# A change to a kernel

A Trainium2 kernel in raw Bass. Each change is traced through the code before it is run; then its result is given, and at the end why.

## The inputs

From the reference program:

~~~python
D_MODEL = 1024
BATCH = 1
SEQ = 256
DEPTH = 2
N_HEADS = 16
HEAD_DIM = D_MODEL // N_HEADS
N_MIXERS = 2
GRID_W = 64
NA_ROWS = 8
NA_COLS = 16
DIL_GROUPS = ((128, 1), (512, 4), (2048, 16))
N_GROUPS = len(DIL_GROUPS)
BAND_BLOCK = 128
D_FF = -(-8 * D_MODEL // (3 * 256)) * 256
RMS_EPS = 1e-6
NEG_INF = -1e30
N_A_LAYERS = (DEPTH + 1) // 2
N_B_LAYERS = DEPTH // 2
D_MIX = D_MODEL
GROUP_W = D_MIX // 4
HEAD_DIM_2 = 64
GLA_HEADS = GROUP_W // HEAD_DIM_2
GLA_GATE_RANK = 16
GLA_GATE_NORMALIZER = 16.0
GLA_CHUNK = 64
FOX_HEADS = GROUP_W // HEAD_DIM_2
FOX_BLOCK = 128
SSM_HEADS = GROUP_W // HEAD_DIM_2
SSM_HEAD_DIM = HEAD_DIM_2
SSM_GROUPS = 2
SSM_STATE = 128
SSM_CONV = 4
SSM_CHUNK = 128
SSM_XBC = GROUP_W + 2 * SSM_GROUPS * SSM_STATE
SC_GROUPS = 4
SC_CONV = 3
D_FF_2 = 2816
EPS = 1e-6
GLA_COLS = 4 * GROUP_W + GLA_GATE_RANK
FOX_COLS = 3 * GROUP_W + FOX_HEADS
SSM_COLS = GROUP_W + SSM_XBC + SSM_HEADS
SC_COLS = 3 * GROUP_W
_drawn_inputs = setup_inputs
def setup_inputs(seed=0):
    out = dict(first_inputs(seed))
    for name, value in second_inputs(seed + 1).items():
        if name != "x":
            out[name + "_2"] = value
    return out
def setup_inputs(seed=0):
    import zlib
    import numpy as np
    out = dict(_drawn_inputs(seed))
    spreads = {}
    factors = {'norm_ffn_post': 2.782,
     'ffn1_norm_2': 8.0,
     'mix_norm_2': 3.292,
     'gla_b_gate_2': 6.726,
     'gla_norm_2': 28.487,
     'fox_b_forget_2': 14.021,
     'fox_q_norm_2': 8.0,
     'fox_k_norm_2': 8.0,
     'fox_out_norm_2': 53.327,
     'ssm_conv_b_2': 19.191,
     'ssm_D_2': 26.72,
     'ssm_norm_2': 54.885,
     'sc_out_norm_2': 57.078,
     'ffn2_norm_2': 8.0}
    for name, (base, spread) in spreads.items():
        noise = np.random.default_rng([zlib.crc32(name.encode()), seed]).standard_normal(out[name].shape)
        drawn = base * np.exp(spread * noise) if base else spread * noise
        out[name] = jnp.asarray(drawn.astype(out[name].dtype))
    for name, factor in factors.items():
        out[name] = (out[name] * factor).astype(out[name].dtype)
    return out
~~~

## The kernel

This version passes the check below. Parts that the changes do not touch are left out, as marked.

~~~python
from contextlib import ExitStack
import numpy as np
from concourse import mybir
F32 = mybir.dt.float32
FR = mybir.dt.float32r
U32 = mybir.dt.uint32
ALU = mybir.AluOpType
ACT = mybir.ActivationFunctionType
AX = mybir.AxisListType
D = 1024
S = 256
FF = 2816
NF = FF // 128
NK = 8
# ... lines 15 to 98 left out
    def up(self, *names):
        self.n += self.by
        for name in names:
            self.at[name if isinstance(name, tuple) else (name,)] = self.n
        return self.sem, self.by
    def of(self, *name):
        return self.sem, self.at[name] if self.known else 1
class Line:
    def __init__(self, on):
        self.on = on
        self.passed = {}
    def wait_ge(self, sem, n):
        if self.passed.get(sem.name, 0) < n:
            self.passed[sem.name] = n
            self.on.wait_ge(sem, n)
# ... lines 114 to 127 left out
def build(nc, w_all, x_in, w_gu, cst, dist, prm, post, rpb, out):
    ctx = ExitStack()
    with ctx:
# ... lines 131 to 149 left out
        def arena(specs):
            c = ExitStack()
            made = {}
            with c:
                for name, shape, dt in specs:
                    made[name] = c.enter_context(nc.sbuf_tensor(name, shape, dt))
            return made
        att = [("pA0", [128, 512], F32), ("pA1", [128, 512], F32), ("tA0", [128, 512], F32), ("tA1", [128, 512], F32)]
        def att_of(tag):
            return [(tag + n, s, d) for n, s, d in att]
        AN = arena(att_of("n") + [("nV", [128, 4, D], F32), ("nq", [128, 4, 512], F32),
                                  ("nB", [128, NH * 256], F32), ("nrb", [128, 2, S], F32),
# ... lines 162 to 174 stand in the diff
                    ("fgb", [128, D], F32), ("ftm", [128, 2, D], F32), ("fsj", [128, 2, D], F32),
                    ("fth", [128, 2, 512], F32)])
        AH = arena([("hce", [128, 6, S], F32), ("hqa", [128, 2, S], F32), ("hg3", [128, 512], F32),
                    ("hg4", [128, 512], F32)] + att_of("h") +
# ... lines 179 to 196 left out
        P = [ctx.enter_context(nc.psum_tensor(f"P{i}", [128, 512], F32)) for i in range(8)]
# ... lines 198 to 205 left out
        mm, tx, ta, th = (signal(n) for n in ("pe_proj", "pe_turn", "pe_att", "pe_mix"))
        hi, ax, aa, af, ah = (signal(n) for n in ("act_wh", "act_x", "act_att", "act_ffn", "act_mix"))
        lo, vx, va, vf, vh = (signal(n) for n in ("dve_wl", "dve_x", "dve_att", "dve_ffn", "dve_mix"))
# ... lines 209 to 223 left out
        ident = cst_("ident", 128)
# ... lines 225 to 238 left out
        def toks(t):
            return slice(t * 128, t * 128 + 128)
# ... lines 241 to 246 left out
        def natural(ap):
            return ap.rearrange("p (r c) -> p r c", r=4)
        def columns(ap):
            return ap.rearrange("p (c r) -> p r c", r=4)
        def xbank(s, t, q):
            return 6 * (1 - t) + q if s == 0 else (6, 3)[q] if s == 3 else 6 + (q if s <= 4 else t)
        def qbank(n):
# ... lines 254 to 259 stand in the diff
            if s == 7:
                return ((0, 2), (1, 3), (7, 6), (4, 5))[j % 4] if j < NF - 1 else (1, 0)
            return (((7, 3), (5, 6), (0, 1), (2, 4)) if s in TOK_FIRST else ((0, 3), (1, 4), (7, 6), (2, 5)))[j % 4]
        SQJ = {0: AN["nV"][:, 1:3, :], 1: AN["nV"][:, 0:2, :], 2: AF["fsj"], 3: AD["dsj"], 5: AF["fsj"], 6: H["hxn"], 8: AF["fsj"],
# ... lines 264 to 268 left out
        NPA, NTA = ([AN[n + str(h)] for h in range(2)] for n in ("npA", "ntA"))
        DPA, DTA = ([AD[n + str(h)] for h in range(2)] for n in ("dpA", "dtA"))
        def sp_program(e):
# ... lines 272 to 278 left out
            def gain_row(s, gb):
                if s:
                    q.wait_ge(*mm.of("half", s - 1, 1, 1))
                    q.wait_ge(*vx.of("lo", s, 1, 7))
                    q.wait_ge(*ax.of("sq", s, 1, 1))
# ... lines 284 to 287 left out
            q.on.dma_start(nx[:, 1, :], placed(1, slice(0, D))).then_inc(*s_x[1][0].up(0))
# ... lines 289 to 291 left out
            for m in range(RAW, len(PL)):
                fetch(m)
                if RAW <= m < RAW + 4:
                    i = m - RAW
                    n = slice(i * 4 * 256, (i + 1) * 4 * 256)
                    q.on.dma_start(AN["nB"][:, n], rpb[:, n]).then_inc(*s_rpb[i].up(0))
# ... lines 298 to 303 left out
                if m == BASE[2] + 5:
                    q.wait_ge(*mm.of("half", 1, 1, 1))
                    q.wait_ge(*vx.of("lo", 2, 1, 7))
                    q.wait_ge(*ax.of("sq", 2, 1, 1))
                    q.on.dma_start(AD["dgb"][:, 0:768], dist).then_inc(*s_dist.up(0))
# ... lines 309 to 314 left out
            for h in range(2):
                for t in range(2):
                    q.wait_ge(*vx.of("x", 9, h, t))
                    q.on.dma_start(out[0, toks(t), halfs(h)], xs[:, t, halfs(h)]).then_inc(*s_out[t][h].up(0))
# ... lines 319 to 322 left out
        def pe_program(e):
            t_ = Line(e)
            held = {}
            def claim(b):
                for sig, *name in held.pop(b, ()):
                    t_.wait_ge(*sig.of(*name))
            def mul(o, l, r, start, stop):
                return t_.on.matmul(o, l, r, start=start, stop=stop, skip_group_check=True)
# ... lines 331 to 345 left out
            def feat(s, m, b, c0=0, c1=8, between=None):
# ... lines 347 to 352 left out
                for j in range(n):
                    o = P[b][:, j * S:(j + 1) * S]
                    for c in range(c0, c1):
                        for t in range(2):
                            t_.wait_ge(*ax.of("hi", s, t, c))
# ... lines 358 to 368 left out
            def beside(s, m, banks, c0=0, c1=8, low_first=False):
                h4 = wh[m % RING][:, :].rearrange("p (j c n) -> p j c n", j=2, c=NK)
                l4 = wl[m % RING][:, :].rearrange("p (j c n) -> p j c n", j=2, c=NK)
                def high(j, start, end):
# ... lines 373 to 376 left out
                    for c in range(c0, c1):
                        for t in range(2):
                            t_.wait_ge(*ax.of("hi", s, t, c))
# ... lines 380 to 397 left out
            def couple(s, m, banks, sig, names, between=None):
                h4 = wh[m % RING][:, :].rearrange("p (j c n) -> p j c n", j=2, c=NK)
                l4 = wl[m % RING][:, :].rearrange("p (j c n) -> p j c n", j=2, c=NK)
                for j, b in enumerate(banks):
                    claim(b)
                    t_.wait_ge(*hi.of(m))
                    for c in range(NK):
                        for t in range(2):
                            t_.wait_ge(*ax.of("hi", s, t, c))
# ... lines 407 to 432 left out
            def block(s, m, i, c, t, banks, names=(), perm=False):
# ... lines 434 to 440 left out
                else:
                    t_.wait_ge(*ax.of("hi", s, t, c))
# ... lines 443 to 478 left out
            def gates_first(s):
                m = BASE[s]
                place = [(0, 0), (0, 4), (1, 0), (1, 4)]
                banks = ((0, 1), (2, 4))
                def part(p, t):
                    g, c0 = place[p]
                    for i in range(4):
                        names = [("tok", s, g, t)] if p % 2 and i == 3 else []
                        if t and i == 3:
                            names.append(("piece", m + p))
                        block(s, m + p, i, c0 + i, t, (banks[g][t],), names)
                        if t == 0:
                            border(s, 4 * p + i)
# ... lines 492 to 543 left out
            def ffn(s):
# ... lines 545 to 557 left out
                def after(i, t):
# ... lines 559 to 563 left out
                    elif s < 9:
# ... lines 565 to 567 left out
                        if t == 1 and i == 41:
                            turn(s + 1, 0, 1)
                half(s, m + NF, DOWN, lambda c: (AF["fhh"][:, c, :], AF["fhl"][:, c, :]),
# ... lines 571 to 613 stand in the diff
                if t == 1 and i == 15:
                    turn(s + 1, 0, 1)
            def opnd_att(s):
                oh, ol = (AN["noh"], AN["nol"]) if s == 0 else (AD["doh"], AD["dol"])
                return lambda c: (oh[:, c, :], ol[:, c, :])
            def warm(b, n):
                for i in range(n):
                    t_.on.transpose(P[b][:, 0:128], ident, ident)
            def values_start(banks):
                def high(m, i, t):
                    c = 2 * m + i
                    t_.wait_ge(*ax.of("hi", 0, t, c))
# ... lines 626 to 652 left out
                for part in (high, low):
                    for i in range(2):
                        for t in range(2):
                            part(1, i, t)
            def na():
# ... lines 658 to 664 left out
                    tok(0, m, 2 * m, banks)
                for i in range(4):
                    held[2 + i] = [(aa, "V", 0, i)]
# ... lines 668 to 689 stand in the diff
                     dbanks(0), 2, after)
# ... lines 691 to 713 stand in the diff
                V_ = AD["dV"]
                if t == 0:
                    claim(b)
                t_.wait_ge(*aa.of("V", 2, 2, 3))
                t_.wait_ge(*va.of("V", 2, 2, 1))
                for y in range(2):
# ... lines 720 to 731 stand in the diff
                t_.wait_ge(*s_cst.of(0))
                b0 = BASE[2]
                banks = ((0, 1), (2, 4))
                values_first(2, banks)
                for i in range(4):
                    held[banks[i // 2][i % 2]] = [(aa, "V", 2, 0, i)]
                factors(2, 3)
                for z in (1, 2):
                    banks = ((6, 7), (3, 5)) if z == 1 else ((2, 4), (0, 1))
                    for m in range(4):
                        tok(2, b0 + 4 * z + m, 2 * m, banks, None, True)
                        if z == 1 and m == 0:
                            claim(0)
                            t_.wait_ge(*vx.of("rbp", 2))
                            for t in range(2):
                                k = mul(P[0][:, t:t + 1], AD["drb"][0:1, toks(t)], one[0:1, :], True, True)
                            k.then_inc(*tx.up(("rr", 2)))
                            held[0] = [(vx, "rr", 2)]
                    for i in range(4):
                        held[banks[i // 2][i % 2]] = [(aa if i >= 2 else va, "V", 2, z, i)]
                for f in range(8):
# ... lines 753 to 780 stand in the diff
                    output_border(2, i, t)
                half(2, b0 + 36, LAST, opnd_att(2), lambda c: (ax.of("oh", 2, c), vx.of("ol", 2, c)),
                     dbanks(2), 2, after)
            def hybrid(s):
# ... lines 785 to 894 left out
                def probs(f):
                    for i, b in enumerate(((3, 4), (2, 3))[f]):
                        h = 2 * f + i
                        claim(b)
                        t_.wait_ge(*ah.of("e", s, h))
                        for c in range(3):
                            k = t_.on.transpose(P[b][:, toks(c)], H["hpA" + str(i)][:, toks(c)], ident)
                        k.then_inc(*th.up(("t", s, h)))
                        held[b] = [(vh if i else ah, "c", s, h)]
                def values(f):
# ... lines 905 to 907 left out
                    for i in range(2):
                        h, tA, o = 2 * f + i, H["htA" + str(i)], P[b][:, toks(i)]
# ... lines 910 to 1045 left out
        def act_program(e):
# ... lines 1047 to 1067 left out
            def enter(s):
                a.wait_ge(*mm.of("half", s - 1, 1, 1))
                a.wait_ge(*vx.of("lo", s, 1, 7))
                for h in range(2):
                    for t in range(2):
                        a.wait_ge(*ax.of("sq", s, h, t))
            def turn(s, t, q):
# ... lines 1075 to 1077 left out
                for j in range(4):
                    c = 4 * q + j
                    a.on.activation(xh[:, c, toks(t)], P[b][:, toks(j)], ACT.Identity, bias=0.0,
                                    scale=par(name, l, c)).then_inc(*ax.up(("hi", s, t, c)))
            def squares(s, h, t):
                a.wait_ge(*(s_x[t][h * (1 - t)].of(0) if s == 0 else vx.of("x", s - 1, h, t)))
                a.on.activation(SQJ[s][:, t, halfs(h)], (xs if s else nx)[:, t, halfs(h)], ACT.Square, bias=0.0, scale=1.0,
                                accum_out=ss[:, 2 * h + t:2 * h + t + 1]).then_inc(*ax.up(("sq", s, h, t)))
            def root(dst, src, sig, ready, *name):
# ... lines 1087 to 1089 left out
                a.on.activation(dst, dst, ACT.Exp, bias=0.0, scale=-0.5).then_inc(*sig.up(name))
# ... lines 1091 to 1102 left out
            def post_squares(s, h, t, banks):
                a.wait_ge(*mm.of("half", s, h, t))
                a.on.activation(SQJ[s + 1][:, t, halfs(h)], P[banks[2 * h + t]][:, :], ACT.Square, bias=0.0,
                                scale=rr_[:, t:t + 1] if s in FFNS else 1.0,
                                accum_out=ss[:, 8 + 2 * h + t:9 + 2 * h + t]).then_inc(*ax.up(("psq", s, h, t)))
# ... lines 1108 to 1151 left out
            def ffn(s):
# ... lines 1153 to 1161 left out
                def aside(j, z):
# ... lines 1163 to 1165 left out
                    a.on.activation(AF["ft"][:, z, :], P[fbanks(s, j)[z]][:, S:2 * S],
                                    ACT.Copy).then_inc(*af.up(("side", s, j, z)))
                for j in range(j0, NF):
# ... lines 1169 to 1180 left out
                    a.on.activation(AF["fhh"][:, j, :], fh[:, j % 3, :], ACT.Copy).then_inc(*af.up(("hh", s, j)))
# ... lines 1182 to 1193 left out
            def exp(s, i, pA, sm, rows, scale):
# ... lines 1195 to 1197 left out
                for z, (c0, w) in enumerate(rows):
                    n = a.on.activation(pA[:, c0:c0 + w], pA[:, c0:c0 + w], ACT.Exp, bias=sm[:, i % 4, 2 + z:3 + z],
                                        scale=scale, accum_out=sm[:, i % 4, 4 + z:5 + z])
                n.then_inc(*ah.up(("e", s, i)))
            def turned_probs(s, i, tA, bank, w):
# ... lines 1203 to 1205 left out
                a.on.activation(tA[:, 0:w], P[bank][:, 0:w], ACT.Copy).then_inc(*ah.up(("c", s, i)))
            def exps(s, n, pA, sm, rows, scale):
                for h in range(2):
                    a.wait_ge(*va.of("m", s, n, h))
                    if n >= 2:
# ... lines 1211 to 1228 stand in the diff
                    a.wait_ge(*ta.of("s", 0, f - 4))
                a.on.activation(AN["nq"][:, f % 4, j * S:(j + 1) * S], P[qbank(2 * f + j)][:, S:2 * S],
                                ACT.Copy).then_inc(*aa.up(("side", 0, f, j)))
            def side_dil(f, z, j):
                a.wait_ge(*mm.of("part", BASE[2] + 12 + 3 * f + z, j))
                if f >= 2:
                    a.wait_ge(*ta.of("s", 2, 2 * f - 3))
                o = AD["dq"][:, (f % 2) * 3 + z, j * S:(j + 1) * S]
                i = P[qbank(2 * (3 * f + z) + j)][:, S:2 * S]
                if z or j == 0:
                    o, i = near(o), far(i)
                a.on.activation(o, i, ACT.Copy).then_inc(*aa.up(("side", 2, f, z, j)))
            def out_dil(f):
# ... lines 1242 to 1252 stand in the diff
                for i in range(16):
                    if i % 4 == 0:
                        ahead(min(m + i // 4 + 2, BASE[s + 1] - 1))
                    attend(i)
                post_end(s, dbanks(s))
            def na():
# ... lines 1259 to 1269 left out
                a.wait_ge(*mm.of("piece", 3))
                for i in range(4):
                    a.on.activation(AN["nV"][:, i // 2 * 3, halfs(i % 2)], P[2 + i][:, :], ACT.Identity, bias=0.0,
# ... lines 1273 to 1295 stand in the diff
                b0 = BASE[2]
                a.wait_ge(*s_cst.of(0))
                ahead(b0 + 5)
                enter(2)
                for z in range(3):
# ... lines 1301 to 1309 left out
                    for i in (range(2, 4) if z else range(4)):
                        t, hf, b = i // 2, i % 2, banks[i]
                        if z == 0:
                            k = a.on.activation(AD["dV"][:, 0, t, halfs(hf)], P[b][:, :], ACT.Identity, bias=0.0,
                                                scale=rr_[:, t:t + 1])
                        else:
                            for c in range(2):
                                p, o = slice(64 * c, 64 * c + 64), 64 * ((c + z - 1) % 2)
                                k = a.on.activation(AD["dV"][o:o + 64, 1 + c, t, halfs(hf)], P[b][p, :], ACT.Identity, bias=0.0,
                                                    scale=rp_[p, t:t + 1])
                        k.then_inc(*aa.up(("V", 2, z, i)))
                for f in range(8):
# ... lines 1322 to 1348 stand in the diff
                        out_dil(7)
                drain(2, b0 + 36, attend)
            def hybrid(s):
# ... lines 1352 to 1363 left out
                def flush(c):
# ... lines 1365 to 1369 left out
                    for j in range(2):
                        n = a.on.activation(YOP[c][0][:, j * S:(j + 1) * S], P[b][:, j * S:(j + 1) * S], ACT.Identity,
                                            bias=0.0, scale=par(names[c], l, j))
                    n.then_inc(*ah.up(("yh", s, c)))
                def side(dst, m, banks, z):
                    for j, b in enumerate(banks):
                        a.wait_ge(*mm.of("part", m, j))
                        a.on.activation(dst[:, j, :], P[b][:, S:2 * S], ACT.Copy).then_inc(*ah.up(("side", s, z, j)))
                def probs(h):
                    k = str(h % 2)
                    exp(s, h, H["hpA" + k], H["hsmA"], ((0, 128), (128, 256)), 1.0)
# ... lines 1381 to 1388 left out
                a.on.activation(H["hex"][0:24, :], P[6][32:56, 0:S], ACT.Copy).then_inc(*ah.up(("hex", s)))
                ahead(m + 4)
                a.wait_ge(*th.of("ext", s))
                a.on.activation(flat(H["hext"][:, :, :]), P[7][:, 0:48], ACT.Copy).then_inc(*ah.up(("ext", s)))
# ... lines 1393 to 1395 left out
                a.on.activation(sm[:, 32:48], sm[:, 16:32], ACT.Exp, bias=0.0, scale=-1.0).then_inc(*ah.up(("ze", s)))
                a.wait_ge(*ah.of("ze", s))
                a.on.activation(sm[:, 32:48], sm[:, 32:48], ACT.Ln, bias=one, scale=1.0).then_inc(*ah.up(("zl", s)))
                a.on.activation(sm[:, 112:116], par("ssm_A_log_2", l, 0, 4), ACT.Exp).then_inc(*ah.up(("ea", s)))
# ... lines 1400 to 1420 left out
                a.on.activation(Xs[:, :], P[1][:, :], ACT.Copy).then_inc(*ah.up(("xs", s)))
                a.wait_ge(*th.of("bt", s))
                a.on.activation(Bt_[:, :], P[2][:, 0:256], ACT.Copy).then_inc(*ah.up(("bt", s)))
                root(sm[:, 80:96], nw[:, 2, 0:16], ah, gh.of("v", s, "qk"), "root", s, "qk")
                a.wait_ge(*vh.of("nacs", s))
                a.on.activation(eac, nacs, ACT.Exp, bias=0.0, scale=-1.0).then_inc(*ah.up(("eac", s)))
                a.wait_ge(*vh.of("den", s))
                a.on.activation(den, den, ACT.Exp).then_inc(*ah.up(("den", s)))
                a.wait_ge(*th.of("nF", s))
                a.on.activation(NFR, P[3][:, 0:256], ACT.Copy).then_inc(*ah.up(("nF", s)))
                ahead(m + 9)
                a.wait_ge(*vh.of("lsum", s, 0))
                a.on.activation(LS[:, halfs(0)], LS[:, halfs(0)], ACT.Exp).then_inc(*ah.up(("ls", s, 0)))
                a.wait_ge(*th.of("gu", s))
                for f in range(2):
                    n = a.on.activation(g1[:, f * S:(f + 1) * S], P[1][:, f * S:(f + 1) * S], ACT.Identity,
                                        bias=par("gla_b_gate_2", l, f), scale=1.0)
                n.then_inc(*ah.up(("g1", s)))
                a.wait_ge(*vh.of("lsum", s, 1))
                a.on.activation(LS[:, halfs(1)], LS[:, halfs(1)], ACT.Exp).then_inc(*ah.up(("ls", s, 1)))
# ... lines 1441 to 1443 left out
                a.on.activation(ST[:, :], P[4][:, 0:256], ACT.Copy).then_inc(*ah.up(("st", s)))
                a.wait_ge(*ah.of("g2a", s))
                a.on.activation(g2[:, :], g2[:, :], ACT.Exp, bias=0.0, scale=-1.0).then_inc(*ah.up(("g2e", s)))
                a.wait_ge(*ah.of("g2e", s))
                a.on.activation(g2[:, :], g2[:, :], ACT.Ln, bias=one, scale=1.0).then_inc(*ah.up(("g2l", s)))
# ... lines 1449 to 1455 left out
                a.on.activation(g3[:, :], g2[:, :], ACT.Exp, bias=0.0, scale=1.0 / 16).then_inc(*ah.up(("e3", s)))
                a.on.activation(g4[:, :], g2[:, :], ACT.Exp, bias=0.0, scale=-1.0 / 16).then_inc(*ah.up(("e4", s)))
# ... lines 1458 to 1460 left out
                a.on.activation(g5[:, :], g5[:, :], ACT.Exp, bias=0.0, scale=1.0 / 16).then_inc(*ah.up(("e5", s)))
# ... lines 1462 to 1470 left out
                a.on.activation(g1[:, :], P[1][:, :], ACT.Copy).then_inc(*ah.up(("ket", s)))
# ... lines 1472 to 1488 left out
                for f in range(2):
                    for hb in range(2):
                        p0, c0 = 64 * hb, f * 128 + 64 * hb
# ... lines 1492 to 1537 left out
        def dve_program(e):
# ... lines 1539 to 1614 left out
            def post_first(s, t, gb, tmp, banks):
                v.wait_ge(*ax.of("psq", s, 0, t))
# ... lines 1617 to 1619 left out
            def post_tile(s, t, gb, tmp, banks):
                vv, qq, dst = nw[:, 1, t:t + 1], nw[:, 1, 16 + t:17 + t], ss[:, 14 + t:15 + t]
                v.wait_ge(*ax.of("psq", s, 1, t))
# ... lines 1623 to 1626 left out
                v.wait_ge(*ax.of("proot", s, t))
# ... lines 1628 to 1747 left out
            def turned_probs(s, i, tA, bank, w):
# ... lines 1749 to 1751 left out
                v.on.tensor_copy(tA[:, 0:w], P[bank][:, 0:w]).then_inc(*vh.up(("c", s, i)))
# ... lines 1753 to 1757 left out
                v.on.tensor_tensor(o, grp(psum, nr), bc(sm[:, i % 4, 6:6 + nr], 64),
                                   ALU.mult).then_inc(*vh.up(("o", s, i)))
            def both_scores(s, n, pA, sm, rows, bias, scale):
# ... lines 1761 to 1771 stand in the diff
                    v.on.tensor_scalar(sm[:, q, 2:2 + nr], sm[:, q, 0:nr], -scale, None, ALU.mult).then_inc(*va.up(("m", s, n, h)))
            def shares(s, n, pA, sm, rows):
                nr = len(rows)
                for h in range(2):
                    q = n % 2 * 2 + h
                    v.wait_ge(*aa.of("e", s, n, h))
# ... lines 1778 to 1784 stand in the diff
                def bias(h, z):
                    at = (2 * p + h) * 256 + 128 * z
                    return AN["nB"][:, at:at + 128]
                both_scores(0, p, NPA, AN["nsmA"], ((0, 128), (128, 128)), bias, 1.0)
            def shares_na(p):
                shares(0, p, NPA, AN["nsmA"], ((0, 128), (128, 128)))
            def scores_dil(n):
                v.wait_ge(*ga.of(n // 2 * 2 + 1))
                both_scores(2, n, DPA, AD["dsmA"], ((0, 384),),
                            lambda h, z: AD["dB"][:, n // 2 % 2 * 2 + h, n % 2 * 384:n % 2 * 384 + 384], 0.125)
            def shares_dil(n):
# ... lines 1796 to 1802 stand in the diff
                v.on.tensor_tensor(far(AD["dol"][:, f, :]), near(P[6][:, 0:S]), far(AD["doh"][:, f, :].bitcast(F32)),
                                   ALU.subtract).then_inc(*vx.up(("ol", 2, f)))
            def drain(s, m, attend, gb, tmp):
                for i in range(16):
# ... lines 1807 to 1809 left out
                    elif i % 4 == 0:
                        ahead(min(m + i // 4 + 2, BASE[s + 1] - 1))
                post_end(s, gb, tmp, dbanks(s))
            def na():
# ... lines 1814 to 1825 left out
                v.on.tensor_copy(rq[:, 1, :], rb[:, :]).then_inc(*va.up(("rq", 0)))
                def part(f, j):
                    o = AN["nq"][:, f % 4, j * S:(j + 1) * S]
                    v.wait_ge(*aa.of("side", 0, f, j))
                    v.wait_ge(*mm.of("part", 4 + f, j))
                    v.on.tensor_tensor(o, P[qbank(2 * f + j)][:, 0:S], o, ALU.add).then_inc(*va.up(("sum", 0, f, j)))
                    v.wait_ge(*va.of("rq", 0))
                    v.wait_ge(*va.of("sum", 0, f, j))
                    v.on.tensor_tensor(o, o, rq[:, j, :], ALU.mult).then_inc(*va.up(("q", 0, f) if j else ("q0", 0, f)))
                part(0, 0)
                part(0, 1)
# ... lines 1837 to 1859 stand in the diff
                b0 = BASE[2]
                v.wait_ge(*s_cst.of(0))
# ... lines 1862 to 1866 left out
                v.on.tensor_copy(near(AD["drb"][:, :]), far(rb[:, :])).then_inc(*vx.up(("rbp", 2)))
                v.wait_ge(*tx.of("rr", 2))
                v.on.tensor_copy(rp_[:, :], P[0][:, 0:2]).then_inc(*vx.up(("rr", 2)))
                def evict(z, banks):
                    v.wait_ge(*mm.of("piece", b0 + 4 * z + 3))
                    v.wait_ge(*vx.of("rr", 2))
                    for hf in range(2):
# ... lines 1874 to 1877 left out
                        k.then_inc(*va.up(("V", 2, z, hf)))
# ... lines 1879 to 1882 left out
                def part(f, z, j):
                    o = AD["dq"][:, (f % 2) * 3 + z, j * S:(j + 1) * S]
                    i, r = P[qbank(2 * (3 * f + z) + j)][:, 0:S], rb[:, :]
                    v.wait_ge(*aa.of("side", 2, f, z, j))
                    v.wait_ge(*mm.of("part", b0 + 12 + 3 * f + z, j))
                    if z or j == 0:
                        r = AD["drb"][:, :]
                        v.on.tensor_tensor(near(o), far(i), near(o), ALU.add).then_inc(*va.up(("sum", 2, f, z, j)))
                    else:
                        v.on.tensor_tensor(o, i, o, ALU.add).then_inc(*va.up(("sum", 2, f, z, j)))
                    v.wait_ge(*va.of("sum", 2, f, z, j))
                    v.on.tensor_tensor(o, o, r, ALU.mult).then_inc(*va.up(("q", 2, f, z) if j else ("q0", 2, f, z)))
                for f in range(8):
                    for z in range(3):
# ... lines 1897 to 1926 stand in the diff
                        out_dil(7)
                drain(2, b0 + 36, attend, AD["dgb"], AD["dtmp"])
            def hybrid(s):
# ... lines 1930 to 1942 left out
                def couple(dst, m, banks, z):
                    for j, b in enumerate(banks):
                        v.wait_ge(*ah.of("side", s, z, j))
                        v.wait_ge(*mm.of("part", m, j))
# ... lines 1947 to 1956 left out
                def probs(h):
                    rows = ((0, 128), (128, 256))
                    scores(s, h, (1, 7, 0, 5)[h], H["hpA0" if h % 2 == 0 else "hpA1"], hp, rows,
                           [FM[:, c0:c0 + w] for c0, w in rows], 1.0)
# ... lines 1961 to 1971 left out
                def state(c):
# ... lines 1973 to 1976 left out
                    for f in range(2):
                        for hb in range(2):
                            p0, c0 = 64 * hb, f * 128 + 64 * hb
# ... lines 1980 to 2216 left out
                        k = g.on.tensor_copy(near(AD["dxp"][:, i, c, :]), far(x[:, c, :].bitcast(F32)))
# ... lines 2218 to 2223 left out
                    g.on.tensor_scalar(AD["dB"][:, h % 4, 0:768], AD["dgb"][:, 0:768], float(np.float32(-8.0 * slope)), None,
                                       ALU.mult).then_inc(*ga.up(h))
# ... lines 2226 to 2302 left out
        def _(e):
            sp_program(e)
        @block.scalar
        def _(e):
            act_program(e)
        @block.vector
        def _(e):
            dve_program(e)
        @block.gpsimd
        def _(e):
            pool_program(e)
        @block.tensor
        def _(e):
            pe_program(e)
def constants():
# ... lines 2318 to 2335 left out
    for t in range(2):
# ... lines 2337 to 2339 left out
        for z in (1, 2):
            for a in range(2):
                n = slice(t * 128 + 64 * a, t * 128 + 64 * a + 64)
                own = dd[n, n]
# ... lines 2344 to 2346 left out
def packed(inputs):
# ... lines 2348 to 2356 left out
    for m, d in enumerate(pl):
# ... lines 2358 to 2369 left out
        else:
            _, name, l, k, step, col, cols = d
# ... lines 2372 to 2384 left out
        both = np.concatenate([inputs["fox_b_forget_2"][l], inputs["ssm_dt_bias_2"][l]])
# ... lines 2386 to 2418 left out
~~~

## The check

Each version is built for the chip and then run in the instruction-level simulator with its race detector on. The run must end, and the outputs must be finite and agree with the reference within bounds. A version can fail by a data race, a semaphore race, a deadlock, NaN or inf, wrong values, a read of memory that it has not written, or a refusal by the build. The simulator fills memory that was never written with NaN and refuses most reads of bytes that still belong to an earlier tile.

## Change 1, to the kernel above

~~~diff
--- before.py
+++ after.py
@@ -162,13 +162,13 @@
                                   ("ngb", [128, D], F32), ("ntm", [128, 2, D], F32), ("noh", [128, NK, S], FR),
                                   ("nol", [128, NK, S], FR), ("nsmA", [128, 4, 8], F32)])
         nx = AN["ntm"]
-        AD = arena([("dxp", [128, 2, NK, S], FR)] + att_of("d") +
+        AD = arena([("dxp", [128, 2, NK, S], FR)] + [("d" + n, [128, 768], d) for n, _, d in att] +
                    [("dV", [128, 3, 2, D], F32), ("dq", [128, 6, 512], F32),
-                    ("dD", [128, 2, 512], F32), ("dB", [128, 4, 1024], F32), ("dsmA", [128, 4, 8], F32),
+                    ("dD", [128, 2, 512], F32), ("dB", [128, 4, 768], F32), ("dsmA", [128, 4, 8], F32),
                     ("drb", [128, S], F32)])
         AD["doh"], AD["dol"] = AD["dxp"][:, 0, :, :], AD["dxp"][:, 1, :, :]
         AD["dgb"] = AD["dD"][:, :, :].rearrange("p a b -> p (a b)")
-        AD["dtmp"] = AD["dB"][:, 0:2, :]
+        AD["dtmp"] = AD["dB"][:, :, :].rearrange("p a b -> p (a b)")[:, 0:2048].rearrange("p (a b) -> p a b", a=2)
         AD["dsj"] = AD["dq"][:, 0:4, :].rearrange("p (a b) c -> p a (b c)", a=2)
         AF = arena([("fhh", [128, NF, S], FR), ("fhl", [128, NF, S], FR),
                     ("fs", [128, 2, S], F32), ("ft", [128, 2, S], F32), ("fg", [128, 2, 512], F32), ("fh", [128, 3, S], F32),
@@ -254,6 +254,13 @@
             return (7, 0, 1)[n % 3]
         def obank(f):
             return 7 if f == 7 else 6
+        def sbanks(n):
+            return (2, 3) if n % 2 == 0 else (4, 5)
+        def slot(s, n, c0, w):
+            a = n % 2 * (256 if s == 0 else 384) + c0
+            return slice(a, a + w)
+        def ocols(p):
+            return slice(256, 512) if p % 2 and p < 6 else slice(0, 256)
         def dbanks(s):
             return (0, 1, 4, 5) if s == 0 else (0, 7, 4, 5)
         def fbanks(s, j):
@@ -571,43 +578,50 @@
                      lambda c: (af.of("hh", s, c), vf.of("hl", s, c)), (2, 3, 4, 5), 2 if s in POST else 1, after)
             def scores_na(p):
                 t_.wait_ge(*va.of("q", 0, p))
+                banks = sbanks(p)
                 for h in range(2):
-                    claim(2 + h)
+                    claim(banks[h])
                 for b in range(4):
                     o = 64 * (b % 2)
                     for key, at, w in SEGMENTS[b]:
                         for h in range(2):
                             q = AN["nq"][64 * h:64 * h + 64, p % 4, :]
                             at_ = b // 2 * 128 + at
-                            k = mul(P[2 + h][o:o + 64, at_:at_ + w], q[:, 64 * b:64 * b + 64], q[:, S + key:S + key + w],
+                            k = mul(P[banks[h]][o:o + 64, at_:at_ + w], q[:, 64 * b:64 * b + 64], q[:, S + key:S + key + w],
                                     True, True)
                 k.then_inc(*ta.up(("s", 0, p)))
                 for h in range(2):
-                    held[2 + h] = [(va, "r", 0, p, h)]
+                    held[banks[h]] = [(va, "r", 0, p, h)]
             def probs(s, n, pA, banks, place):
                 for h in range(2):
                     b = banks[h]
                     claim(b)
                     t_.wait_ge(*va.of("n", s, n, h))
                     for c in range(len(place)):
-                        k = t_.on.transpose(P[b][:, toks(place[c])], pA[h][:, toks(c)], ident)
+                        k = t_.on.transpose(P[b][:, toks(place[c])], pA[h][:, slot(s, n, 128 * c, 128)], ident)
                     k.then_inc(*ta.up(("t", s, n, h)))
                     held[b] = [(aa, "c", s, n, h)]
             def values_na(p):
                 b = obank(p)
-                claim(b)
+                if p % 2 == 0 or p > 5:
+                    claim(b)
+                o = P[b][:, ocols(p)]
                 t_.wait_ge(*aa.of("V", 0, p // 4))
                 t_.wait_ge(*aa.of("V", 0, 2 + p // 4))
                 t_.wait_ge(*ga.of("V", p // 4, 5))
                 for y in range(4):
                     for h in range(2):
                         t_.wait_ge(*aa.of("c", 0, p, h))
-                        k = mul(P[b][64 * h:64 * h + 64, 64 * y:64 * y + 64],
-                                AN["nV"][:, y, (2 * p + h) * 64:(2 * p + h) * 64 + 64], NTA[h][:, 64 * y:64 * y + 64], True, True)
-                k.then_inc(*ta.up(("o", 0, p)))
+                        k = mul(o[64 * h:64 * h + 64, 64 * y:64 * y + 64],
+                                AN["nV"][:, y, (2 * p + h) * 64:(2 * p + h) * 64 + 64], NTA[h][:, slot(0, p, 64 * y, 64)],
+                                True, True)
+                if p > 5:
+                    k.then_inc(*ta.up(("o", 0, p)))
+                elif p % 2:
+                    k.then_inc(*ta.up(("o", 0, p - 1), ("o", 0, p)))
                 held[b] = [(vx, "ol", 0, p)]
             def probs_na(p):
-                probs(0, p, NPA, (4, 5) if p < 7 else (2, 3), (0, 1))
+                probs(0, p, NPA, sbanks(p) if p < 7 else (2, 3), (0, 1))
             def output_border(s, i, t):
                 if t == 1 and i == 13:
                     turn(s + 1, 0, 0)
@@ -668,22 +682,29 @@
                 factors(0)
                 for f in range(8):
                     def between():
-                        if f >= 2:
+                        if f >= 2 and f % 2 == 0:
+                            scores_na(f - 2)
+                            scores_na(f - 1)
+                            if f >= 4:
+                                values_na(f - 4)
+                                values_na(f - 3)
+                        if f >= 3 and f % 2:
+                            probs_na(f - 3)
                             probs_na(f - 2)
-                        if f >= 1:
-                            scores_na(f - 1)
-                        if f >= 3:
-                            values_na(f - 3)
                     couple(0, 4 + f, [qbank(2 * f + j) for j in range(2)], va, (f,), between)
                 def after(i, t):
                     if i == 0:
+                        scores_na(6)
+                        scores_na(7)
+                        values_na(4)
+                        values_na(5)
+                    if i == 4:
                         probs_na(6)
-                        scores_na(7)
-                        values_na(5)
-                    if i == 5:
+                    if i == 6:
                         probs_na(7)
+                    if i == 7:
                         values_na(6)
-                    if i == 7:
+                    if t == 0 and i == 9:
                         values_na(7)
                     output_border(0, i, t)
                 half(0, 12, LAST, opnd_att(0), lambda c: (ax.of("oh", 0, c), vx.of("ol", 0, c)),
@@ -691,23 +712,24 @@
             def scores_dil(n):
                 f, t = n // 2, n % 2
                 t_.wait_ge(*va.of("q", 2, f, 2))
+                banks = sbanks(n)
                 for h in range(2):
-                    claim(2 + h)
+                    claim(banks[h])
                 for h in range(2):
                     q = AD["dq"][64 * h:64 * h + 64, (f % 2) * 3, :]
-                    mul(P[2 + h][:, 0:256], q[:, toks(t)], q[:, S:2 * S], True, True)
+                    mul(P[banks[h]][:, 0:256], q[:, toks(t)], q[:, S:2 * S], True, True)
                 for z in (1, 2):
                     for c in range(2):
                         for h in range(2):
                             q = AD["dq"][64 * h:64 * h + 64, (f % 2) * 3 + z, :]
                             own, o = t * 128 + 64 * c, 256 + 64 * ((c + z - 1) % 2)
-                            k = mul(P[2 + h][64 * c:64 * c + 64, o:o + 64], q[:, own:own + 64], q[:, S + own:S + own + 64],
+                            k = mul(P[banks[h]][64 * c:64 * c + 64, o:o + 64], q[:, own:own + 64], q[:, S + own:S + own + 64],
                                     True, True)
                 k.then_inc(*ta.up(("s", 2, n)))
                 for h in range(2):
-                    held[2 + h] = [(va, "r", 2, n, h)]
+                    held[banks[h]] = [(va, "r", 2, n, h)]
             def probs_dil(n):
-                probs(2, n, DPA, (4, 5) if n < 15 else (2, 3), (0, 1, 2))
+                probs(2, n, DPA, sbanks(n) if n < 15 else (2, 3), (0, 1, 2))
             def values_dil(n):
                 f, t = n // 2, n % 2
                 b = 6
@@ -720,12 +742,12 @@
                     for h in range(2):
                         t_.wait_ge(*aa.of("c", 2, n, h))
                         mul(P[b][64 * h:64 * h + 64, toks(t)], V_[:, 0, y, (2 * f + h) * 64:(2 * f + h) * 64 + 64],
-                            DTA[h][:, toks(y)], y == 0, False)
+                            DTA[h][:, slot(2, n, 128 * y, 128)], y == 0, False)
                 for c in range(2):
                     for h in range(2):
                         o = t * 128 + 64 * c
                         k = mul(P[b][64 * h:64 * h + 64, o:o + 64], V_[:, 1 + c, t, (2 * f + h) * 64:(2 * f + h) * 64 + 64],
-                                DTA[h][:, 256 + 64 * c:320 + 64 * c], False, c == 1)
+                                DTA[h][:, slot(2, n, 256 + 64 * c, 64)], False, c == 1)
                 k.then_inc(*ta.up(("o", 2, n)))
                 held[b] = [(vx, "ol", 2, f)]
             def dil():
@@ -753,28 +775,26 @@
                     for z in range(3):
                         def between():
                             if f and z == 0:
-                                if f >= 2:
-                                    probs_dil(2 * f - 3)
                                 scores_dil(2 * f - 2)
+                                scores_dil(2 * f - 1)
                                 if f >= 2:
                                     values_dil(2 * f - 4)
+                                    values_dil(2 * f - 3)
+                            if f and z == 2:
+                                probs_dil(2 * f - 2)
+                                probs_dil(2 * f - 1)
                         couple(2, b0 + 12 + 3 * f + z, [qbank(2 * (3 * f + z) + j) for j in range(2)], va, (f, z), between)
-                        if f and z == 1:
-                            probs_dil(2 * f - 2)
-                            scores_dil(2 * f - 1)
-                            if f >= 2:
-                                values_dil(2 * f - 3)
                 def after(i, t):
                     if i == 0:
-                        probs_dil(13)
                         scores_dil(14)
+                        scores_dil(15)
                         values_dil(12)
-                    if i == 3:
+                        values_dil(13)
+                    if i == 4:
                         probs_dil(14)
-                        scores_dil(15)
-                        values_dil(13)
+                    if i == 6:
+                        probs_dil(15)
                     if i == 7:
-                        probs_dil(15)
                         values_dil(14)
                     if t == 0 and i == 9:
                         values_dil(15)
@@ -1211,18 +1231,19 @@
                         a.wait_ge(*va.of("n", s, n - 2, h))
                     q = n % 2 * 2 + h
                     for z, (c0, w) in enumerate(rows):
-                        k = a.on.activation(pA[h][:, c0:c0 + w], pA[h][:, c0:c0 + w], ACT.Exp, bias=sm[:, q, 2 + z:3 + z],
+                        p = pA[h][:, slot(s, n, c0, w)]
+                        k = a.on.activation(p, p, ACT.Exp, bias=sm[:, q, 2 + z:3 + z],
                                             scale=scale, accum_out=sm[:, q, 4 + z:5 + z])
                     k.then_inc(*aa.up(("e", s, n, h)))
             def both_probs(s, n, tA, banks, w=512):
                 for h in range(2):
                     a.wait_ge(*ta.of("t", s, n, h))
-                    if n:
-                        a.wait_ge(*ta.of("o", s, n - 1))
-                    a.on.activation(tA[h][:, 0:w], P[banks[h]][:, 0:w], ACT.Copy).then_inc(*aa.up(("c", s, n, h)))
+                    if n >= 2:
+                        a.wait_ge(*ta.of("o", s, n - 2))
+                    a.on.activation(tA[h][:, slot(s, n, 0, w)], P[banks[h]][:, 0:w], ACT.Copy).then_inc(*aa.up(("c", s, n, h)))
             def out_na(p):
                 a.wait_ge(*ta.of("o", 0, p))
-                a.on.activation(natural(AN["noh"][:, p, :]), columns(P[obank(p)][:, 0:S]), ACT.Copy).then_inc(*ax.up(("oh", 0, p)))
+                a.on.activation(natural(AN["noh"][:, p, :]), columns(P[obank(p)][:, ocols(p)]), ACT.Copy).then_inc(*ax.up(("oh", 0, p)))
             def side_na(f, j):
                 a.wait_ge(*mm.of("part", 4 + f, j))
                 if f >= 4:
@@ -1242,11 +1263,11 @@
                 a.wait_ge(*ta.of("o", 2, 2 * f + 1))
                 a.on.activation(far(AD["doh"][:, f, :]), near(P[6][:, 0:S]), ACT.Copy).then_inc(*ax.up(("oh", 2, f)))
             def probs_na(p):
-                both_probs(0, p, NTA, (4, 5) if p < 7 else (2, 3), 256)
+                both_probs(0, p, NTA, sbanks(p) if p < 7 else (2, 3), 256)
             def exps_na(p):
                 exps(0, p, NPA, AN["nsmA"], ((0, 128), (128, 128)), 1.0)
             def probs_dil(n):
-                both_probs(2, n, DTA, (4, 5) if n < 15 else (2, 3), 384)
+                both_probs(2, n, DTA, sbanks(n) if n < 15 else (2, 3), 384)
             def exps_dil(n):
                 exps(2, n, DPA, AD["dsmA"], ((0, 384),), 0.125)
             def drain(s, m, attend):
@@ -1273,23 +1294,29 @@
                                     scale=rr_[:, i // 2:i // 2 + 1]).then_inc(*aa.up(("V", 0, i)))
                 for f in range(8):
                     side_na(f, 0)
-                    if f >= 2:
+                    if f >= 3 and f % 2:
+                        probs_na(f - 3)
                         probs_na(f - 2)
-                    if f >= 1:
+                    if f >= 2 and f % 2 == 0:
+                        exps_na(f - 2)
                         exps_na(f - 1)
                     side_na(f, 1)
-                    if f >= 3:
+                    if f >= 4 and f % 2 == 0:
+                        out_na(f - 4)
                         out_na(f - 3)
                     ahead(f + 6)
                 def attend(i):
                     if i == 0:
-                        probs_na(6)
+                        exps_na(6)
+                        out_na(4)
                         out_na(5)
                         exps_na(7)
                     if i == 5:
+                        probs_na(6)
+                    if i == 7:
                         probs_na(7)
                         out_na(6)
-                    if i == 7:
+                    if i == 9:
                         out_na(7)
                 drain(0, 12, attend)
             def dil():
@@ -1322,27 +1349,25 @@
                     for z in range(3):
                         if f and z == 0:
                             ahead(b0 + 12 + 3 * f + z + 2)
-                        if f >= 2 and z == 2:
-                            out_dil(f - 2)
                         side_dil(f, z, 0)
-                        if f >= 2 and z == 0:
-                            probs_dil(2 * f - 3)
+                        if f and z == 2:
+                            probs_dil(2 * f - 2)
+                            probs_dil(2 * f - 1)
                         if f and z == 0:
                             exps_dil(2 * f - 2)
+                            exps_dil(2 * f - 1)
                         if z or f == 0:
                             ahead(b0 + 12 + 3 * f + z + 2)
                         side_dil(f, z, 1)
-                        if f and z == 1:
-                            probs_dil(2 * f - 2)
-                            exps_dil(2 * f - 1)
+                        if f >= 2 and z == 1:
+                            out_dil(f - 2)
                 def attend(i):
                     if i == 0:
-                        probs_dil(13)
                         exps_dil(14)
-                    if i == 3:
-                        probs_dil(14)
                         exps_dil(15)
                         out_dil(6)
+                    if i == 5:
+                        probs_dil(14)
                     if i == 7:
                         probs_dil(15)
                     if i == 9:
@@ -1761,11 +1786,11 @@
                 v.wait_ge(*ta.of("s", s, n))
                 nr = len(rows)
                 for h in range(2):
-                    if n:
-                        v.wait_ge(*ta.of("t", s, n - 1, h))
+                    if n >= 2:
+                        v.wait_ge(*ta.of("t", s, n - 2, h))
                     q = n % 2 * 2 + h
                     for z, (c0, w) in enumerate(rows):
-                        k = v.on.tensor_tensor_reduce(pA[h][:, c0:c0 + w], P[2 + h][:, c0:c0 + w], bias(h, z), 1.0, -3e38,
+                        k = v.on.tensor_tensor_reduce(pA[h][:, slot(s, n, c0, w)], P[sbanks(n)[h]][:, c0:c0 + w], bias(h, z), 1.0, -3e38,
                                                       ALU.add, ALU.max, sm[:, q, z:z + 1])
                     k.then_inc(*va.up(("r", s, n, h)))
                     v.wait_ge(*va.of("r", s, n, h))
@@ -1778,7 +1803,8 @@
                     v.on.reciprocal(sm[:, q, 6:6 + nr], sm[:, q, 4:4 + nr]).then_inc(*va.up(("d", s, n, h)))
                     v.wait_ge(*va.of("d", s, n, h))
                     for z, (c0, w) in enumerate(rows):
-                        k = v.on.tensor_scalar(pA[h][:, c0:c0 + w], pA[h][:, c0:c0 + w], sm[:, q, 6 + z:7 + z], None, ALU.mult)
+                        p = pA[h][:, slot(s, n, c0, w)]
+                        k = v.on.tensor_scalar(p, p, sm[:, q, 6 + z:7 + z], None, ALU.mult)
                     k.then_inc(*va.up(("n", s, n, h)))
             def scores_na(p):
                 v.wait_ge(*s_rpb[p // 2].of(0))
@@ -1796,7 +1822,7 @@
                 shares(2, n, DPA, AD["dsmA"], ((0, 384),))
             def out_na(p):
                 v.wait_ge(*ax.of("oh", 0, p))
-                v.on.tensor_tensor(natural(AN["nol"][:, p, :]), columns(P[obank(p)][:, 0:S]),
+                v.on.tensor_tensor(natural(AN["nol"][:, p, :]), columns(P[obank(p)][:, ocols(p)]),
                                    natural(AN["noh"][:, p, :].bitcast(F32)), ALU.subtract).then_inc(*vx.up(("ol", 0, p)))
             def out_dil(f):
                 v.wait_ge(*ax.of("oh", 2, f))
@@ -1837,23 +1863,30 @@
                 ahead(6)
                 for f in range(1, 8):
                     part(f, 0)
-                    scores_na(f - 1)
+                    if f % 2 == 0:
+                        for p in (f - 2, f - 1):
+                            scores_na(p)
+                        for p in (f - 2, f - 1):
+                            shares_na(p)
+                    part(f, 1)
                     if f < 7:
                         ahead(f + 5)
-                    shares_na(f - 1)
-                    part(f, 1)
-                    if f >= 3:
+                    if f >= 4 and f % 2 == 0:
+                        out_na(f - 4)
                         out_na(f - 3)
                 ahead(12)
                 def attend(i):
                     if i == 0:
+                        scores_na(6)
                         scores_na(7)
+                        out_na(4)
                         out_na(5)
                     if i == 2:
+                        shares_na(6)
                         shares_na(7)
-                    if i == 5:
+                    if i == 7:
                         out_na(6)
-                    if i == 7:
+                    if i == 9:
                         out_na(7)
                 drain(0, 12, attend, AN["ngb"], AN["ntm"])
             def dil():
@@ -1897,30 +1930,26 @@
                         m = b0 + 12 + 3 * f + z
                         if z == 0:
                             ahead(m + 2)
-                        if f and z == 1:
-                            shares_dil(2 * f - 2)
                         part(f, z, 0)
                         if f and z == 0:
                             scores_dil(2 * f - 2)
+                            scores_dil(2 * f - 1)
+                            shares_dil(2 * f - 2)
                         if z == 1:
                             ahead(m + 2)
-                        if f and z == 2:
+                        part(f, z, 1)
+                        if f and z == 0:
                             shares_dil(2 * f - 1)
-                        if f >= 2 and z == 2:
+                        if f >= 2 and z == 1:
                             out_dil(f - 2)
-                        part(f, z, 1)
-                        if f and z == 1:
-                            scores_dil(2 * f - 1)
                         if z == 2 and f < 7:
                             ahead(m + 2)
                 def attend(i):
                     if i == 0:
                         scores_dil(14)
+                        scores_dil(15)
                     if i == 1:
                         shares_dil(14)
-                    if i == 3:
-                        scores_dil(15)
-                    if i == 4:
                         shares_dil(15)
                         out_dil(6)
                     if i == 9:
~~~

### Trace

1. Hunks in order.
- Arena AD: `dpA0/1`, `dtA0/1` grow to [128,768]; `dB` shrinks to [128,4,768]; `dtmp` becomes the first 2048 flat columns of `dB`.
- New helpers `sbanks(n)` ((2,3) even, (4,5) odd), `slot`, `ocols`.
- PE `scores_*` write `sbanks`; `probs` reads `slot`; `values_na` writes halves of bank 6 in pairs, one "o" increment per pair for p<6; loops and `after` reordered.
- ACT `exps`, `both_probs` use `slot`, `both_probs` waits on "o" n-2; `out_na` reads `ocols`; loops reordered.
- DVE `both_scores` reads `sbanks(n)`, waits on "t" n-2; `shares` uses `slot`; loops reordered.

2. Shapes and space. For s=0 `slot` reaches 256+256=512 of 512; for s=2, 384+384=768 of 768. AD gains 4×1024 B and loses 4×1024 B: net zero. `dtmp` takes 2048 of 3072 columns, [128,2,1024] as before. The Pool write `dB[:, h % 4, 0:768]` and the bias read at `n % 2 * 384` fit.

3. Banks in the na loop. At f=2, `scores_na(0)` claims 2,3 and `scores_na(1)` claims 4,5, all held by "V". At f=3, `probs_na(0)` claims 2+h (held by "r") and waits on "n"; `held[b]` becomes "c". At f=4, `scores_na(2)` claims on "c",0 and `scores_na(3)` on "c",1. Projection banks are 7,0,1, apart from these.

4. Bank 6 pairs. `values_na(0)` claims and writes 0:256; `values_na(1)` writes 256:512 unclaimed. Can a reader meet that second write? ACT `out_na(0)` waits on ("o",0,0), raised only by the last matmul of p=1. The Trainium skill, "TensorE: Matmul & The Clock Gate", states matmuls complete in program order, so both halves are done. Every matmul is `True, True` and overwrites; cleared bits leave data intact.

5. ACT against DVE on bank 6. ACT issues `out_na(0)` (cols 0:256, raises "oh",0) then `out_na(1)` (cols 256:512), whose only wait ("o",0,1) is already passed. DVE `out_na(0)` waits on "oh",0 alone and reads `P[6][:, 0:256]` on all 128 partitions. Is it ordered against ACT's read of 256:512? The Trainium skill, "PSUM — Partial Sum Buffer", states ScalarE-read with VectorE-read on one bank × quadrant collides, disjoint columns included. An earlier DVE wait on a later ACT instruction would order them. DVE order at f=4: `part(4,0)`, scores, shares, `part(4,1)`, `out_na(0)`. `part(4,1)` waits on "side",4,1, which ACT issues before `out_na(0)`. `ahead(f + 5)` has its body left out; ACT's own `ahead(f + 6)` follows the outs, index 10 at f=4, while DVE's is 9. No printed line orders the two reads. The same holds at f=6 (p=2,3).

6. Tail of the same pair. ACT at i==0: `exps_na(6)`, `out_na(4)`, `out_na(5)`, `exps_na(7)`. DVE at i==0: `scores_na(6)`, `scores_na(7)`, `out_na(4)`, `out_na(5)`. DVE `out_na(4)` again waits only on "oh",4 while ACT reads the other half for p=5. Here DVE is likely idle at that wait, so the overlap is near certain.

7. Claim of bank 6 for the next pair. `held[6]` is overwritten to ("ol",0,1) by `values_na(1)`; `values_na(2)` claims it. DVE `out_na(1)` follows "oh",1 and DVE `out_na(0)` on the same counter, so all four reads precede the write. `values_na(6)` claims ("ol",0,5); p=7 uses bank 7, cols 0:256.

8. na tail banks. dbanks(0) is (0,1,4,5), and `scores_na(7)` now writes 4,5 at i==0, setting `held` to ("r",0,7,h). `probs_na(7)` uses (2,3), claiming "c",6; ACT's `probs_na(7)` reads (2,3) too. Whether `half` claims 4,5 late, after these scores, lies in left-out lines; the old tail used 4,5 for `probs_na(6)` at i==5's predecessor i==0 equally early. The `after` conditions `i == 0`, `4`, `6`, `7` carry no t test; the calling pattern is left out.

9. Tail waits, na. PE i==4 `probs_na(6)` needs "n",6 from DVE i==2, which needs "e",6 from ACT i==0. PE i==6 `probs_na(7)` claims "c",6 from ACT i==5, needing "t",6 from PE i==4. PE i==7 `values_na(6)`; ACT i==7 `probs_na(7)` waits "t",7 and "o",5, then `out_na(6)` waits "o",6. PE i==9 `values_na(7)` needs "c",7. ACT `attend(i)` runs without PE block waits except `ahead`. No cycle among printed lines, provided chunks 6 and 7 are consumed after i=7 and 9; `LAST` is left out, and the dil tail has i==9 for chunk 7 in the passing code.

10. pA and tA slots. DVE scores n writes slot n%2 after "t",n-2,h, the last reader of that slot. ACT `both_probs` writes the tA slot after "o",n-2: `probs_na(2)` at f=5 waits ("o",0,0), raised at PE f=4. `probs_na(6)` waits "o",4, PE i==0. `sm` row q = n%2*2+h: `exps` waits "n",n-2; DVE writes rows behind "t",n-2, which follows "n",n-2.

11. Loop deadlock, na f=2. PE `between` waits "q",1 (DVE `part(1,1)`, done). ACT `side_na(2,0)`, `exps_na(0)` waits "m" from DVE scores after `part(2,0)`. DVE `shares_na` waits "e"; ACT then `side_na(2,1)`. `nq` slot f%4 is rewritten after ("s",0,f-4): at f=4 "s",0 came at f=2; at f=5 "s",1 likewise. Acyclic.

12. dil loop. PE f,z=0: scores 2f-2, 2f-1, values 2f-4, 2f-3; z=2: probs. `values_dil(2f-4)` claims ("ol",2,f-3), issued by DVE at f-1, z=1. `side_dil` waits ("s",2,2f-3), raised at PE f-1, z=0. ACT `exps_dil(2f-1)` needs DVE scores before `part(f,0,1)`; DVE `shares_dil(2f-2)` needs the first exps. `scores_dil` waits `ga.of(n // 2 * 2 + 1)`, the same head pair for both n; the Pool's reuse waits for `dB` are left out. `out_dil` has ACT read bank 6, then DVE after "oh": one ACT read per f, so no overlap. `doh` aliases `dxp`, read by the permuted value projections before the loop; `out_dil(0)` at f=2 follows "o" on PE, later than those matmuls.

13. dil tail. `values_dil(12)` at i==0 claims "ol",5 (DVE f=7, z=1). `values_dil(14)` at i==7 claims "ol",6 from DVE i==1. `probs_dil(15)` claims 2,3 on "c",14 from ACT i==5. Banks 4,5 hold "r",15 before `half` needs them. Chain is consistent.

14. Weighing. No deadlock, shape or space fault follows from printed lines. The finding of steps 5 and 6 stands: DVE `out_na(p)` reads bank 6 while ACT `out_na(p+1)` reads the other half, with no ordering, first at f=4. It is a read against a read on disjoint columns, so it counts only as a bank conflict, which the PSUM page makes a hardware error. The forecast is a data race by PSUM bank conflict, with a pass as the main alternative should the detector ignore read-read pairs.

Verdict before the run: it fails with a data race (chance of passing: 38 in 100).

### Result

The version failed with a data race.

~~~text
PsumBankConflict: PSUM bank conflict (core 0): DVE READ(P6) and the earlier Activation READ(P6) both use PSUM bank 6, partitions 0-31, and nothing orders them: the earlier instruction is Activation instruction #74 and engine DVE is only synchronized with Activation instructions through #73.
Prior Instruction I-1087 : ACT Activation out=[dt.float32r@noh_set+256:[[2048, 128], [1, 256]]] in=[dt.float32@P6_set+256:[[512, 128], [1, 4], [4, 64]], 0, 1, 0] func=ActivationFunctionType.Copy  update:S[act_x]++1
Current Instruction I-3942 : DVE TensorTensor wait:S[act_x]>=23 out=[dt.float32r@nol_set:[[2048, 128], [1, 256]]] in=[dt.float32@P6_set:[[512, 128], [1, 4], [4, 64]], dt.float32@noh_set:[[2048, 128], [1, 256]]] op=AluOpType.subtract  update:S[dve_x]++1
~~~

## Trying a fix

Step 5 found it: P6_set+256 and noh_set+256 mark ACT `out_na(1)`, instruction #74, while DVE's `act_x>=23` reaches only #73, `out_na(0)`. DVE `out_na` must wait for the pair's last "oh"; that one line also mends p=2 and p=4, step 6's tail.

~~~diff
--- before.py
+++ after.py
@@ -1822,5 +1822,5 @@
                 shares(2, n, DPA, AD["dsmA"], ((0, 384),))
             def out_na(p):
-                v.wait_ge(*ax.of("oh", 0, p))
+                v.wait_ge(*ax.of("oh", 0, p | 1 if p < 6 else p))
                 v.on.tensor_tensor(natural(AN["nol"][:, p, :]), columns(P[obank(p)][:, ocols(p)]),
                                    natural(AN["noh"][:, p, :].bitcast(F32)), ALU.subtract).then_inc(*vx.up(("ol", 0, p)))
~~~

For p below 6 DVE now waits until ACT has read both halves of bank 6, and the next pair's matmuls still claim on DVE's later "ol". ACT issues the two `out_na` calls back to back with no DVE wait between, so no cycle arises. Space and increments stay unchanged. The remaining risk is a second fault in the reordered tail or the dil loop, where `half`, `LAST` and the Pool waits are left out; a pass is likelier. Chance of passing: 77 in 100.

The patched version passed the check.

The run confirms that the one-line wait closes the reported conflict; the patched version was not run on a chip. It cures the fault. It gives up only the overlap of DVE's first subtraction with ACT's second copy, which the bank rule forbids. The same line covers p=2,3 and p=4,5, which no run tested alone. The pass also answers the forecast's doubt about the tail and the left-out lines, for this check.

## Why change 1 failed

The rule comes from the Trainium skill, "PSUM — Partial Sum Buffer": two engines that access one bank × quadrant at the same time collide, ScalarE-read with VectorE-read included, even at disjoint columns.

The same DVE wait was safe before the change. There each `values_na(p)` ran `claim(b)`, and for p=1 to 6 bank 6 was held by `(vx, "ol", 0, p - 1)`, so ACT's next read followed DVE's. The change skips that claim for p=1, 3 and 5.

By that page a chip raises `PSUM_COLLISION`, and mostly returns wrong data to the readers, when the reads overlap in time (not run).

The trace in hindsight. Step 5 decided it, by naming the two reads and the rule; steps 4 and 7, on the paired writes and the next claim, hold.

The failing run settles step 5's doubt that the left-out `ahead` might order the reads, and step 14's doubt that read-read pairs are ignored. The repeats at p=2,3 (step 5) and p=4,5 (step 6) were not reported; the message names only the pair p=0,1. Step 6's "near certain" was a timing guess. Steps 8, 9, 12 and 13 rested partly on left-out lines (`half`, `LAST`, `ahead`, the Pool's waits); the patched version keeps that code and passed.

To carry over. When a change packs two results into halves of one PSUM bank and drops the claim between them, check each engine's access of that bank × quadrant, read or write, against the other engines' accesses of either half. Any two by different engines need an order, in either direction. The second engine can wait for the first engine's last read, as in the patch, or the first engine's next read can wait for the second engine's read, as the old claim arranged; a wait that covers only the read of its own columns is not enough.
